# A change to a kernel

A Trainium2 kernel in raw Bass. Each change is traced through the code before it is run; then its result is given, and at the end why.

## The inputs

From the reference program:

~~~python
D_MODEL = 1024
BATCH = 1
SEQ = 512
DEPTH = 1
N_META = 16
EPS = 1e-6
D_FF = 2816
MLA_HEADS = 8
MLA_Q_RANK = 256
MLA_KV_RANK = 128
MLA_NOPE = 64
MLA_ROPE = 32
MLA_V = 64
ROPE_THETA = 10000.0
Q_BLOCK = 128
GDN_HEADS = 8
GDN_DK = 64
GDN_DV = 64
CONV_K = 4
CHUNK = 64
SPLITS = (MLA_Q_RANK, MLA_KV_RANK, MLA_ROPE,
          GDN_HEADS * GDN_DK, GDN_HEADS * GDN_DK, GDN_HEADS * GDN_DV,
          GDN_HEADS, GDN_HEADS, GDN_HEADS * GDN_DV,
          D_MODEL, D_MODEL)
D_IN = sum(SPLITS)
GDN_CONV_CH = 2 * GDN_HEADS * GDN_DK + GDN_HEADS * GDN_DV
HEAD_DIM = 64
D_MIX = D_MODEL
A_HEADS = D_MIX // 2 // HEAD_DIM
A_KV = A_HEADS // 4
B_HEADS = D_MIX // 2 // HEAD_DIM
B_KV = B_HEADS // 4
D_A = A_HEADS * HEAD_DIM
D_B = B_HEADS * HEAD_DIM
KV_A = A_KV * HEAD_DIM
KV_B = B_KV * HEAD_DIM
N_HEADS_TOTAL = A_HEADS + B_HEADS
SWA_WINDOW = 128
ATTN_BLOCK = 128
CMP_LEN = 32
CMP_STRIDE = 16
CMP_HIDDEN = 256
SEL_LEN = 64
SEL_TOPK = 16
NSA_WINDOW = 512
NSA_Q_CHUNK = 32
def setup_inputs(seed=0):
    out = dict(first_inputs(seed))
    for name, value in second_inputs(seed + 1).items():
        if name != "x":
            out[name + "_2"] = value
    return out
def setup_inputs(seed=0):
    import zlib
    import numpy as np
    out = dict(_drawn_inputs(seed))
    spreads = {}
    factors = {'ffn1_norm': 5.821,
     'mix_norm': 4.563,
     'q_norm': 8.0,
     'kv_norm': 8.0,
     'gdn_norm': 7.908,
     'ffn2_norm': 7.483,
     'final_norm': 2.902,
     'b_ada_2': 8.0,
     'norm_gain_2': 5.818,
     'b_nsa_gate_2': 8.0,
     'q_gain_a_2': 8.0,
     'k_gain_a_2': 8.0,
     'sinks_2': 49.783,
     'q_gain_b_2': 8.0,
     'k_gain_cmp_2': 8.0,
     'k_gain_sel_2': 8.0,
     'k_gain_win_2': 8.0,
     'cmp_pos_k_2': 8.0,
     'cmp_pos_v_2': 3.282,
     'w_cmp_k1_2': 5.766,
     'w_cmp_k2_2': 5.322,
     'rel_bias_2': 4.322}
    for name, (base, spread) in spreads.items():
        noise = np.random.default_rng([zlib.crc32(name.encode()), seed]).standard_normal(out[name].shape)
        drawn = base * np.exp(spread * noise) if base else spread * noise
        out[name] = __import__('jax').numpy.asarray(drawn.astype(out[name].dtype))
    for name, factor in factors.items():
        out[name] = (out[name] * factor).astype(out[name].dtype)
    return out
~~~

## The kernel

This version passes the check below. Parts that the changes do not touch are left out, as marked.

~~~python
import math
from contextlib import ExitStack
import numpy as np
import concourse.bass as bass
from concourse import mybir
P = 128
D_MODEL, SEQ, N_META, D_FF = 1024, 512, 16, 2816
EPS = 1e-6
KD = D_MODEL // P
T1 = N_META + SEQ
HT = T1 // 2
NH = 8
FJ = D_FF // P
FH = FJ // 2
QT = SEQ // P
CH = 64
NCH = (T1 + 48) // CH
PAD = NCH * CH - T1
NU = 4 * NCH
# ... lines 20 to 22 left out
LEVELS = 6
NCMP = 31
NEG = -1.0e30
SLOT = 2048
# ... lines 27 to 33 left out
START = {}
_n = 0
for _name, _c, _ in STREAM:
    START[_name] = _n
# ... lines 38 to 46 left out
    COLS[_name] = _n
    _n += _c
NCOLS = _n
TABS = {}
# ... lines 51 to 57 stand in the diff
NTAB = _n
GROUPS = 4 + 3 * QT
def build(nc, io):
    f32, f32r = mybir.dt.float32, mybir.dt.float32r
    ALU, ACT, AX = mybir.AluOpType, mybir.ActivationFunctionType, mybir.AxisListType
    ctx = ExitStack()
    def sem(name):
        return ctx.enter_context(nc.semaphore(name))
# ... lines 66 to 81 left out
    WHI = place("WHI", [P, 2, SLOT], f32r)
    WLO_AT = top[0] + 4 * SLOT
    WLO = place("WLO", [P, 2, SLOT], f32r)
# ... lines 85 to 87 left out
    CST = place("CST", [P, 8])
# ... lines 89 to 96 left out
    def region(start, *items):
        off, out = start, []
        for name, shape, dtype in items:
            out.append(at(name, shape, dtype, off))
            off += size(shape)
            assert off <= 229344, (name, off)
        return out + [off]
# ... lines 104 to 107 left out
    RSTD, SQ, _ = region(a_u, ("RSTD", [P, T1], f32), ("SQ", [P, KD, T1], f32))
    _, _, GH, GL, TANH, SILU, GF, ADA, SILUC, JUNK, SILUT, _ = region(
# ... lines 110 to 113 left out
    GHS, GLS, _ = region(a_u + size([P, T1]) + size([P, 48]), ("GHS", [P, FH, SEQ], f32r), ("GLS", [P, FH, SEQ], f32r))
    REV = TAB[0:16, TABS["oh"]:TABS["oh"] + 383]
    NROW = NCH * CH
    PR, CT, CTT, CHI, CLO, CF, a_w1 = region(
        a_u, ("PR", [P, 4, T1], f32), ("CT", [P, 2, T1], f32), ("CTT", [P, 2, T1], f32),
        ("CHI", [P, 3, T1], f32r), ("CLO", [P, 3, T1], f32r), ("CF", [P, 3, T1], f32))
    RQ, RK, _ = region(a_u + 8 * size([P, T1]) + size([P, 3, T1]), ("RQ", [P, T1], f32), ("RK", [P, T1], f32))
    ROT, a_rot = region(a_u + 4 * size([P, T1]), ("ROT", [P, 4, SEQ], f32))
# ... lines 122 to 132 stand in the diff
    OTH, OTL, a_tr = region(a_ot, ("OTH", [P, 4, SEQ], f32r), ("OTL", [P, 4, SEQ], f32r))
    GSQ, _ = region(a_tr - size([P, 8, T1]), ("GSQ", [P, 8, T1], f32))
    TR, a_prc = region(a_tr, ("TR", [40, 4, NROW], f32))
    EU, _ = region(a_tr, ("EU", U3, f32))
    PRC, GPB, _ = region(a_prc, ("PRC", [P, 12, NROW], f32), ("GPB", [P, NU], f32))
    CT1 = TAB[:, TABS["cos"]:TABS["cos"] + 2 * T1].rearrange("p (a b) -> p a b", a=2)
    GB, IT, VB, SV, SE, a_se = region(
        arena, ("GB", U3, f32), ("IT", U3, f32), ("VB", U3, f32), ("SV", [P, 2, 4, CH], f32),
        ("SE", [P, 4, CH], f32))
    assert a_se <= a_qk
    IX, QX, a_qx = region(WHI_AT + 4 * SLOT, ("IX", U3, f32), ("QX", U3, f32))
    assert a_qx <= WLO_AT + 4 * SEQ
    VTANH, _ = region(arena + 2 * size(U3), ("VTANH", [P, 4, T1], f32))
# ... lines 146 to 149 left out
    VN, _ = region(a_qk + 3 * size(U3), ("VN", [P, 2, 4, CH], f32))
    UL2, UH2, _ = region(a_prc + 12 * size([P, NROW]) - 2 * size([P, KD, SEQ]), ("UL2", [P, KD, SEQ], f32r),
                         ("UH2", [P, KD, SEQ], f32r))
    GOH, GOL, OSQ, OR, ZT, _ = region(
# ... lines 154 to 161 left out
    W1K, _ = region(a_v + 13 * size([P, SEQ]), ("W1K", [P, 16, 256], f32))
    W1V, _ = region(a_oc - size([P, QT, SEQ]) - size([P, 16, 256]), ("W1V", [P, 16, 256], f32))
    XP, _ = region(a_oc - size([P, QT, SEQ]), ("XP", [P, 2, 16, 64], f32))
    HTN, HCT, _ = region(a_oc, ("HTN", [P, 256], f32), ("HCT", [P, 256], f32))
    CPT, _ = region(a_oc, ("CPT", [NCMP, 2, NH, P], f32))
# ... lines 167 to 170 left out
    KSQ, KRS, _ = region(a_psq, ("KSQ", [P, 32], f32), ("KRS", [P, 32], f32))
    PSQ, PRS = (TAB[:, TABS[x]:TABS[x] + 2 * SEQ].rearrange("p (a b) -> p a b", a=2) for x in ("cos", "lvl"))
    CPB, _ = region(a_v, ("CPB", [P, 4 * NH, NCMP], f32))
    YH, YL, _ = region(arena, ("YH", [P, KD, SEQ], f32r), ("YL", [P, KD, SEQ], f32r))
    PB2, PTS2, NM2, RS2, RI2, NMF, _ = region(
        a_oc, ("PB2", [P, 2, 2, SEQ], f32), ("PTS2", [P, 2, 2, SEQ], f32), ("NM2", [P, 12 * NH], f32),
        ("RS2", [P, 12 * NH], f32), ("RI2", [P, 12 * NH], f32), ("NMF", [P, 2, 16], f32))
    OB, YF, _ = region(a_v, ("OB", [P, SEQ], f32), ("YF", [P, SEQ], f32))
    DSB = KEEP[:, 0:SEQ]
    PS = ctx.enter_context(nc.psum_tensor("PS", [P, 8, 512], f32))
    def tab(name, a=0, b=None):
        b = b if b is not None else P
        return TAB[:, TABS[name] + a:TABS[name] + b]
    def col(name, k=0, n=1):
        return COL[:, COLS[name] + k:COLS[name] + k + n]
    IDENT, ONES, BONES = tab("ident"), tab("ones"), tab("bones")
    EPS_AP = CST[:, 0:1]
# ... lines 188 to 210 left out
    def halves(ap):
        return ap.rearrange("p (a b) -> p a b", a=2)
# ... lines 213 to 216 left out
    hi_rdy, lo_rdy = sem("weights_hi_ready"), sem("weights_lo_ready")
    mm_done, evac = sem("chunk_multiplied"), sem("chunk_evacuated")
# ... lines 219 to 230 left out
    uq_ps, q_act, kn_ps, k_act, kr_rdy, rot_rdy, kr_in = (sem(x) for x in (
        "q_tile_in_psum", "q_nope_copied", "k_tile_in_psum", "k_nope_copied", "k_rope_ready", "q_rope_read", "k_rope_products"))
    s_ps, max_rdy, exp_rdy = sem("scores_in_psum"), sem("max_ready"), sem("exp_ready")
    pt_ps, pt_rdy, pv_done = sem("probs_t_in_psum"), sem("probs_t_ready"), sem("values_done")
# ... lines 235 to 237 left out
    l_sq, l_ss, l_r = sem("qk_conv_squared"), sem("qk_conv_summed"), sem("qk_conv_logs")
# ... lines 239 to 260 left out
    kc_ps, kc_f, kc_sq, kc_ss, kc_r, kc_rdy = (sem(x) for x in (
        "cmp_kv_psum", "cmp_kv_copied", "cmp_k_squared", "cmp_k_summed", "cmp_k_rstd", "cmp_k_ready"))
    cs_ps, cs_z, cs_e, cs_p, ct_ps, ct_ev, co_ps, co_rdy = (sem(x) for x in (
        "cmp_scores", "cmp_shifted", "cmp_exp", "cmp_probs", "cmp_probs_t", "cmp_probs_t_ready",
# ... lines 265 to 272 stand in the diff
        "far_min_ready"))
    U0, I0, G0 = 4 * NH, 4 * QT, QT
    class Chain:
        def __init__(self, eng, s):
# ... lines 277 to 288 left out
        after = chunk_width(ORDER[at_ + 1], 0) if at_ + 1 < len(ORDER) else 0
# ... lines 290 to 330 left out
    def spans(c0, w):
        return [(c0, w)] if w <= 512 else [(c0, w // 2), (c0 + w // 2, w // 2)]
    def pieces(w):
        return [(0, w, 0)] if w <= 512 else [(0, HT, 512 - HT), (HT, HT, 0)]
    def head_pairs():
        out = []
        for qi in range(QT):
            for b, kind in enumerate(("A", "sel", "win")):
# ... lines 339 to 341 left out
                    out.append(dict(qi=qi, b=b, kind=kind, j=j, first=first, w=w, near=min(w, 2 * P),
                                    group=3 * qi + b, last=j == 3))
        return out
    PAIRS = head_pairs()
# ... lines 346 to 351 stand in the diff
            return PS[:, 2 * p:2 * p + 2, :].rearrange("p a b -> p (a b)")[:, a:b]
        return PS[:, 2 * (i % 2) + p, a:b]
    block = ctx.enter_context(nc.Block())
    @block.sync
    def _(sp):
# ... lines 357 to 362 left out
        def load(name):
            def body(n, j, turn, slot, nxt):
                if isinstance(n, int) and n == 0:
                    return
                if not isinstance(n, int) or n >= 2:
                    sp.wait_ge(lo_rdy, n)
# ... lines 369 to 376 left out
        def spread_rows():
            sp.wait_ge(gt_d, 6)
            sp.dma_start(io["rows"][0], RW[B8, 0, :]).then_inc(row_st, 16)
            sp.dma_start(io["rows"][1], RW[A8, 1, :]).then_inc(row_st, 16)
            sp.wait_ge(row_st, 32)
            for i, (t, landed) in enumerate(((EU, kx_ld), (QX, qx_ld))):
                if i:
                    sp.wait_ge(kn_ps, 4)
# ... lines 385 to 397 left out
        for j in range(4):
            sp.wait_ge(evac, n0 + j + 1)
            sp.dma_start(io["out"][2 * j:2 * j + 2].rearrange("k p t -> p k t"),
                         H[:, 2 * j:2 * j + 2, N_META:T1]).then_inc(out_st, 16)
        sp.wait_ge(out_st, 64)
    @block.gpsimd
    def _(pool):
# ... lines 405 to 413 left out
        pool.wait_ge(mm_done, START["uq"])
# ... lines 415 to 441 left out
    def _(pe):
        mm = nc.tensor.matmul
        def mm3(out, slot, c, hi, lo, first, last, w=P):
            mm(out, WHI[:, slot, c:c + w], hi, start=first, stop=False)
            mm(out, WLO[:, slot, c:c + w], hi, start=False, stop=False)
            return mm(out, WHI[:, slot, c:c + w], lo, start=False, stop=last)
# ... lines 448 to 468 left out
        def ffn(f, c0, w):
            hi, lo = parts(3 * f)
            gh, gl = hidden(f)
            for half in range(2):
                def up(n, j, turn, slot, nxt):
# ... lines 474 to 479 left out
                    for k in range(KD):
                        if isinstance(n, int) and n == 0:
                            pe.wait_ge(lo_rdy, 1 + k // (KD // 2))
# ... lines 483 to 490 left out
                    last.then_inc(mm_done, 1)
                def down(n, j, turn, slot, nxt):
                    pe.wait_ge(lo_rdy, n + 2)
# ... lines 494 to 499 left out
                    last.then_inc(mm_done, 1)
# ... lines 501 to 516 left out
        def project(v, inside=None):
            c0, w = NORMS[v]
            hi, lo = parts(v)
            def body(n, j, turn, slot, nxt):
                pe.wait_ge(lo_rdy, n + 2)
# ... lines 522 to 524 left out
                for k in range(KD):
# ... lines 526 to 532 left out
                    for t in range(2):
                        for b, (a, m, c) in enumerate(pieces(w)):
                            last = mm3(PS[:, 4 * slot + (2 if w > 512 else 1) * t + b, c:c + m], slot,
                                       (t * KD + k) * P, hi[:, k, a:a + m], lo[:, k, a:a + m],
                                       k == 0, k == KD - 1)
                last.then_inc(mm_done, 1)
# ... lines 539 to 541 left out
            if j in (3, 5):
                pe.wait_ge(c_r, j // 2)
            into(n, j, turn, slot, nxt)
        stream(pe, "w1", with_latents, straight=True)
# ... lines 546 to 592 stand in the diff
                   IDENT[:, 32:P].rearrange("p (i c) -> p i c", i=3)[:, :, 0:NH], start=True, stop=True)
            for t in range(4):
                last = mm(PS[:, 6, P + NCH * t:P + NCH * (t + 1)],
                          TAB[R8, TABS["sel"] + t * P:TABS["sel"] + (t + 1) * P],
# ... lines 597 to 611 left out
                    last = mm(bank(2), cvu(1, u, p), i64, start=True, stop=True)
            last.then_inc(pr_ps, 1)
        def latent_attention():
            n = len(LATENT)
# ... lines 616 to 624 stand in the diff
                    for p in range(2):
                        h = x["j"] + 4 * p
                        if 0 < i < WIDE:
                            pe.wait_ge(exp_rdy, 2 * (i - 1) + p + 1)
                        q = QH[0:96, h, P * x["qi"]:P * (x["qi"] + 1)]
# ... lines 630 to 654 stand in the diff
                    x, s = LATENT[i - 3], (i - 3) % 2
                    pe.wait_ge(pt_rdy, i - 2)
                    pe.wait_ge(pc_rdy1, i - 2)
                    if i == 3:
# ... lines 659 to 674 stand in the diff
                    pe.wait_ge(ri_rdy, g + 1)
                    pe.wait_ge(pt_rdy, i - 1)
                    for j in range(4):
                        for p in range(2):
                            f = RI1[:, NH * g + 2 * j + p:NH * g + 2 * j + p + 1].to_broadcast([P, CH])
                            last = mm(PS[CH * p:CH * (p + 1), 7, P * j:P * (j + 1)], f, IDENT, start=True, stop=True)
                    last.then_inc(den_ps, 1)
        def pair_attention():
            n = len(PAIRS)
            for i in range(n + 3):
                if i < n:
                    x, s = PAIRS[i], i % 2
                    if i >= 2:
                        pe.wait_ge(exp_rdy, U0 + 2 * (i - 1))
# ... lines 689 to 698 left out
                    last.then_inc(s_ps, 1)
                if 0 <= i - 2 < n:
                    x, s = PAIRS[i - 2], i % 2
                    for p in range(2):
                        pe.wait_ge(exp_rdy, U0 + 2 * (i - 2) + p + 1)
                        if i >= 3:
                            pe.wait_ge((pt_rdy, pc_rdy1)[p], I0 + i - 2)
# ... lines 706 to 708 left out
                        last.then_inc(pt_ps, 1)
                if 0 <= i - 2 < n and PAIRS[i - 2]["last"]:
                    g = PAIRS[i - 2]["group"]
                    pe.wait_ge(ri_rdy, G0 + g + 1)
                    if g:
                        pe.wait_ge(den_rdy, G0 + g)
# ... lines 715 to 719 left out
                if 0 <= i - 3 < n:
                    x, s = PAIRS[i - 3], (i - 3) % 2
                    pe.wait_ge(pt_rdy, I0 + i - 2)
                    pe.wait_ge(pc_rdy1, I0 + i - 2)
# ... lines 724 to 726 left out
                    for t in range(tiles_):
                        for p in range(2):
                            rows = slice(CH * p, CH * (p + 1))
                            v = VT[:, x["first"] + t, P * x["b"] + CH * p:P * x["b"] + CH * (p + 1)]
                            last = mm(PS[rows, 6, P * x["j"]:P * (x["j"] + 1)], v,
# ... lines 732 to 738 stand in the diff
        pe.wait_ge(pt_rdy, len(LATENT))
        pe.wait_ge(pc_rdy1, len(LATENT))
        pe.wait_ge(o_free, QT)
        for b in range(1, NB):
# ... lines 743 to 757 left out
        for g in range(NB // SIDE):
            for lv in range(LEVELS):
# ... lines 760 to 774 left out
                for x in range(SIDE if lv else 0):
                    b = SIDE * g + x
                    pe.wait_ge(ab_rdy, SIDE * ((LEVELS - 1) * g + lv - 1) + x + 1)
# ... lines 778 to 789 left out
            for x in range(SIDE):
                b = SIDE * g + x
                pe.wait_ge(t_rdy, SIDE * (LEVELS * (g + 1) - 1) + x + 1)
# ... lines 793 to 804 left out
        for n in range(NCH):
# ... lines 806 to 808 left out
            for t in range(4):
                for p in range(2):
                    rows, u, _ = tiles(t, p, 0)
# ... lines 812 to 815 left out
            if n < NCH - 1:
                for t in range(4):
                    for p in range(2):
                        rows, u, _ = tiles(t, p, 0)
# ... lines 820 to 824 left out
            for t in range(4):
                for p in range(2):
                    rows, u, _ = tiles(t, p, 0)
# ... lines 828 to 1003 left out
    def _(act):
        A = nc.scalar.activation
        chain = Chain(act, act_chain)
# ... lines 1007 to 1014 left out
        def rstd(out, sums, d, scale=1.0, eps=0):
# ... lines 1016 to 1019 left out
        def row_factors(v):
            c0, w = NORMS[v]
            act.wait_ge(ss_done, TURN[v])
            if v == 0:
                r = RSTD[:, :].rearrange("p (b e n) -> p e b n", b=2, e=2)
                for e in range(2):
                    last = A(r[:, e, :, :], PS[:, e:4:2, e * HT:e * HT + T1 // 4], ACT.Ln, bias=CST[:, 0:1],
                             scale=1.0 / D_MODEL)
# ... lines 1028 to 1068 left out
        A(first_half(WHI, 0), first_half(RAW, 0), ACT.Copy).then_inc(hi_rdy, 1)
# ... lines 1070 to 1072 left out
        A(first_half(WHI, 1), first_half(RAW, 1), ACT.Copy).then_inc(hi_rdy, 1)
# ... lines 1074 to 1080 left out
        A(SILUT[:, :], SILUC[:, :], ACT.Tanh, scale=0.5).then_inc(ct_rdy, 1)
        ready_for_rstd()
        ffn(0, 0, T1)
        def conv_tanh(c):
            for t in (2 * c - 4, 2 * c - 3):
# ... lines 1086 to 1088 left out
                A(CTT[:, t % 2, :], CT[:, t % 2, :], ACT.Tanh, scale=0.5).then_inc(cv_t, 1)
        def conv_squares(c):
            t = 2 * c - 4
            act.wait_ge(cv_s, t + 2)
            A(GSQ[:, t:t + 2, :], PRC[:, t:t + 2, PAD:], ACT.Square).then_inc(l_sq, 2)
        def latents(j):
# ... lines 1095 to 1098 left out
            if j == 4:
                act.wait_ge(gt_d, 1)
                A(TR[R8, 2:4, :], TR[R8, 2:4, :], ACT.Exp).then_inc(gt_a, 1)
                A(CST[R8, 2:3], COL[R8, COLS["alog"]:COLS["alog"] + 1], ACT.Exp).then_inc(gt_a, 1)
                act.wait_ge(gt_a, 2)
                A(TR[R8, 2:4, :], TR[R8, 2:4, :], ACT.Ln, bias=1.0).then_inc(gt_a, 1)
# ... lines 1105 to 1108 left out
            if j == 5:
                act.wait_ge(c_f, 1)
                A(CHI[:, :, :], CF[:, :, :], ACT.Copy).then_inc(c_hi, 1)
# ... lines 1112 to 1120 left out
        stream(act, "w1", with_conv, straight=True)
        n = START["uq"]
        hi_part(n + 1, 1, (n + 1) // 2, WIDTH["ukv"])
        act.wait_ge(kr_in, 3)
# ... lines 1125 to 1147 stand in the diff
                if 0 <= i - 2 < n:
                    w, s = LATENT[i - 2]["w"], i % 2
# ... lines 1150 to 1159 stand in the diff
                        c = 2 * i + p
                        act.wait_ge(max_rdy, c + 1)
                        A(PB1[:, s, p, 0:x["n"]], scores(i, p, 0, x["n"]), ACT.Exp, bias=NM1[:, c:c + 1],
                          scale=-1.0, accum_out=RS1[:, c:c + 1]).then_inc(exp_rdy, 1)
                if 0 <= i - 2 < n and LATENT[i - 2]["last"]:
                    g = LATENT[i - 2]["g"]
# ... lines 1166 to 1168 left out
                    A(DSB1[:, :], PS[:, 7, :], ACT.Copy).then_inc(den_rdy, 1)
# ... lines 1170 to 1174 left out
                if i == 13:
                    act.wait_ge(px_d, 2)
                    A(EU[:, :, :], EU[:, :, :], ACT.Exp).then_inc(eu_a, 1)
                if i == n + 1:
                    act.wait_ge(px_d, 5)
                    for b in range(NB):
                        A(units(IT, b), units(IX, b), ACT.Exp).then_inc(it_a, 1)
                if 0 <= i - 4 < n and LATENT[i - 4]["last"]:
                    qi = LATENT[i - 4]["qi"]
                    act.wait_ge(ot_f, LATENT[i - 4]["g"] + 1)
                    A(OTH[:, 0:4, P * qi:P * (qi + 1)], OTF1[:, :].rearrange("p (f q) -> p f q", f=4),
                      ACT.Copy).then_inc(ot_hi, 1)
        def pair_attention():
            n = len(PAIRS)
            ys = 0
            for i in range(n + 5):
                if 0 <= i - 2 < n:
                    w = PAIRS[i - 2]["w"]
                    act.wait_ge(pt_ps, U0 + 2 * (i - 2) + 1)
                    if i >= 4:
                        act.wait_ge(pv_done, I0 + i - 3)
                    A(PTS2[:, i % 2, 0, 0:w], PS[:, 4, 0:w], ACT.Copy).then_inc(pt_rdy, 1)
                if 0 <= i - 2 < n and PAIRS[i - 2]["last"]:
# ... lines 1198 to 1201 left out
                    A(DSB, PS[:, 7, :], ACT.Copy).then_inc(den_rdy, 1)
                if i < n:
                    x, s = PAIRS[i], i % 2
                    for p in range(2):
                        c = NH * x["group"] + 2 * x["j"] + p
                        act.wait_ge(max_rdy, U0 + 2 * i + p + 1)
                        if i >= 2:
                            act.wait_ge(pt_ps, U0 + 2 * (i - 2) + p + 1)
                        A(PB2[:, s, p, 0:x["w"]], PS[:, 2 - 2 * s + p, 0:x["w"]], ACT.Exp, bias=NM2[:, c:c + 1],
                          scale=-1.0, accum_out=RS2[:, c:c + 1]).then_inc(exp_rdy, 1)
# ... lines 1212 to 1214 left out
                if 0 <= i - 4 < n and PAIRS[i - 4]["last"] and PAIRS[i - 4]["kind"] != "sel":
# ... lines 1216 to 1219 left out
                    A(YH[:, f:f + 4, P * x["qi"]:P * (x["qi"] + 1)],
                      YF[:, :].rearrange("p (f q) -> p f q", f=4), ACT.Copy).then_inc(ot_hi, 1)
# ... lines 1222 to 1379 left out
    def _(dve):
        V = nc.vector
        chain = Chain(dve, dve_chain)
        TT, STT, TS = V.tensor_tensor, V.scalar_tensor_tensor, V.tensor_scalar
# ... lines 1384 to 1392 left out
        def low(v, k):
            c0, w = NORMS[v]
            dve.wait_ge(uh_rdy, KD * ROUND[v] + k + 1)
            hi, lo = parts(v)
# ... lines 1397 to 1590 left out
        def gate_columns():
# ... lines 1592 to 1600 left out
            TS(GPA[:, 1, :], GPA[:, 1, :], -1.0, -math.log(2.0), ALU.mult, ALU.add).then_inc(gt_d, 1)
            TT(GPA[:, 4, :], GPA[:, 3, :], GPA[:, 0, :], ALU.subtract).then_inc(gt_d, 1)
        def with_conv(n, j, turn, slot, nxt):
# ... lines 1604 to 1621 left out
            if j == 5:
                dve.wait_ge(c_hi, 1)
                TT(CLO[:, :, :], CF[:, :, :], CHI[:, :, :].bitcast(f32), ALU.subtract).then_inc(c_lo, 1)
# ... lines 1625 to 1641 left out
        dve.wait_ge(evac, START["uq"])
        n = START["uq"]
        scale = -float(96) ** -0.5
        cos, sin = tab("cos", 0, T1), tab("sin", 0, T1)
        dve.wait_ge(cv_s, 8)
        dve.wait_ge(uq_ps, 4)
        for r in range(2):
            STT(ROT[:, r, :], PS[:, r, 0:SEQ], scale, cos[:, N_META:T1], ALU.mult, ALU.mult)
            last = STT(ROT[:, 2 + r, :], PS[:, 2 + r, 0:SEQ], scale, sin[:, N_META:T1], ALU.mult, ALU.mult)
        last.then_inc(rot_rdy, 1)
        dve.wait_ge(rot_rdy, 1)
        for h in range(NH):
# ... lines 1654 to 1691 stand in the diff
                    dve.wait_ge(pt_ps, 2 * (i - 2) + 2)
                    if i >= 4:
                        dve.wait_ge(pv_done, i - 3)
                    V.tensor_copy(PTS1[:, i % 2, 1, 0:w], PS[:, 5, 0:w]).then_inc(pc_rdy1, 1)
                value_taps(i)
                if 0 <= i - 5 < n and LATENT[i - 5]["last"]:
                    qi = LATENT[i - 5]["qi"]
                    sl = slice(P * qi, P * (qi + 1))
                    dve.wait_ge(ot_hi, LATENT[i - 5]["g"] + 1)
                    TT(OTL[:, 0:4, sl], OTF1[:, :].rearrange("p (f q) -> p f q", f=4),
                       OTH[:, 0:4, sl].bitcast(f32), ALU.subtract).then_inc(ot_lo, 1)
                if 0 <= i - 3 < n and LATENT[i - 3]["last"]:
                    g = LATENT[i - 3]["g"]
                    dve.wait_ge(pv_done, i - 2)
                    dve.wait_ge(den_rdy, g + 1)
                    TT(OTF1[:, :], PS[:, 6, :], DSB1[:, :], ALU.mult).then_inc(o_free, 1)
                    dve.wait_ge(o_free, g + 1)
                    dve.sem_inc(ot_f, 1)
        def pair_attention():
            n = len(PAIRS)
            fars = ys = 0
            def tiles4(ap):
                return ap.rearrange("p (f q) -> p f q", f=4)
            for i in range(n + 6):
# ... lines 1716 to 1727 stand in the diff
                        z = PS[:, 2 - 2 * s + p, w - near:w]
                        first = NSINK[:, h:h + 1] if x["kind"] == "A" else NMF[:, p, fars - 1:fars] if w > near else 3.0e38
                        bias = DT[:, (h if x["kind"] == "A" else 8 + h), 2 * P - near:2 * P]
                        V.tensor_tensor_reduce(z, z, bias, 1.0, first, ALU.add, ALU.min, NM2[:, c:c + 1])\
# ... lines 1732 to 1742 left out
                if 0 <= i - 1 < n and PAIRS[i - 1]["last"]:
# ... lines 1744 to 1746 left out
                    dve.wait_ge(exp_rdy, U0 + 2 * i)
# ... lines 1748 to 1756 left out
                if 0 <= i - 2 < n:
                    w = PAIRS[i - 2]["w"]
                    dve.wait_ge(pt_ps, U0 + 2 * (i - 2) + 2)
                    if i >= 4:
                        dve.wait_ge(pv_done, I0 + i - 3)
                    V.tensor_copy(PTS2[:, i % 2, 1, 0:w], PS[:, 5, 0:w]).then_inc(pc_rdy1, 1)
# ... lines 1763 to 1769 left out
                if 0 <= i - 3 < n and PAIRS[i - 3]["last"]:
                    x = PAIRS[i - 3]
                    g, qi = x["group"], x["qi"]
                    dve.wait_ge(pv_done, I0 + i - 2)
                    dve.wait_ge(den_rdy, G0 + g + 1)
# ... lines 1775 to 2076 left out
        dve.sem_inc(evac, 1)
        next_lo(n + 1, (n + 1) % 2, WIDTH["wi"])
        dve.wait_ge(mm_done, n + 2)
# ... lines 2080 to 2087 left out
        dve.wait_ge(mm_done, n + 1)
# ... lines 2089 to 2091 left out
        def last_product(n, j, turn, slot, nxt):
            next_lo(n, slot, nxt)
            dve.wait_ge(mm_done, n + 1)
# ... lines 2095 to 2105 left out
def tables():
    t = np.zeros((P, NTAB), np.float32)
    def put(name, a):
        t[:a.shape[0], TABS[name]:TABS[name] + a.shape[1]] = a
# ... lines 2110 to 2121 left out
    put("mB", np.where(dist >= 0, 0, -NEG))
    n = np.arange(NCMP)
    ok = np.stack([(16 * n[None] + 31) <= (P * q + p[:, None]) for q in range(QT)], 1).reshape(P, -1)
    put("cneg", np.where(ok, 0, NEG))
    put("c01", ok.astype(np.float32))
    s, c = (p % CH)[:, None], np.arange(CH)[None]
    put("i64", (s == c).astype(np.float32))
    put("mlater", np.where(c >= s, 0, NEG))
    hs = np.zeros((P, 4, NH), np.float32)
# ... lines 2131 to 2136 stand in the diff
    for h in range(NH):
        sel[h, P * (h // 2) + CH * (h % 2):P * (h // 2) + CH * (h % 2 + 1)] = 1
    sel[32:40] = sel[64:72] = sel[0:8]
    put("sel", sel)
    d = 255 - np.arange(383)
    nn = np.maximum(d, 0)
    nf = np.maximum(nn, 1).astype(np.float32)
    large = 16 + (np.log(nf / np.float32(16)) / np.float32(np.log(8.0)) * np.float32(16)).astype(np.int32)
# ... lines 2145 to 2155 left out
def lay_out(x):
# ... lines 2157 to 2179 left out
    uq = x["w_uq"][0].reshape(256, NH, 96)
    rope = uq[:, :, 64:96]
    swap = np.concatenate([rope[:, :, 16:32], rope[:, :, 0:16]], axis=2)
    a["uq"] = tiled(np.concatenate([uq[:, :, 0:64].reshape(256, 512), rope.reshape(256, 256),
                                    swap.reshape(256, 256)], axis=1)).transpose(1, 0, 2).reshape(1, P, SLOT)
    ukv = x["w_ukv"][0].reshape(P, NH, 128)
# ... lines 2186 to 2205 left out
    def put(name, v):
        c[:, COLS[name]:COLS[name] + v.shape[1]] = v
# ... lines 2208 to 2211 left out
    for name, key in (("gdn", "gdn_norm"), ("qa", "q_gain_a_2"), ("qb", "q_gain_b_2"), ("ka", "k_gain_a_2"),
                      ("ks", "k_gain_sel_2"), ("kw", "k_gain_win_2"), ("kc", "k_gain_cmp_2")):
        put(name, np.tile(x[key][0], 2)[:, None])
# ... lines 2215 to 2222 left out
def program(nc, shapes):
# ... lines 2224 to 2226 left out
    io["rows"] = nc.dram_tensor("rows", [2, NH, NCH * CH], mybir.dt.float32).ap()
# ... lines 2228 to 2239 left out
~~~

## The check

Each version is built for the chip and then run in the instruction-level simulator with its race detector on. The run must end, and the outputs must be finite and agree with the reference within bounds. A version can fail by a data race, a semaphore race, a deadlock, NaN or inf, wrong values, a read of memory that it has not written, or a refusal by the build. The simulator fills memory that was never written with NaN and refuses most reads of bytes that still belong to an earlier tile.

## Change 1, to the kernel above

~~~diff
--- before.py
+++ after.py
@@ -51,7 +51,7 @@
 _n = 0
 for _name, _c in [("ident", 128), ("ones", 128), ("bones", 128), ("cos", T1), ("sin", T1),
                   ("mA", 256), ("mB", 256), ("cneg", 4 * NCMP), ("c01", 4 * NCMP), ("i64", CH),
-                  ("mlater", CH), ("hs", 4 * NH), ("lvl", LEVELS * CH), ("sel", 4 * 128),
+                  ("mlater", CH), ("hs", 4 * NH), ("hm", NH), ("lvl", LEVELS * CH), ("sel", 4 * 128),
                   ("oh", 383)]:
     TABS[_name] = _n
     _n += _c
@@ -122,11 +122,12 @@
     KROT = PR
     QH, KH, a_qk = region(arena, ("QH", [96, NH, SEQ], f32), ("KH", [96, NH, T1], f32))
     assert a_qk <= a_u
-    VM, PB1, PTS1, PTM, DSB1, OTF1, NM1, RS1, RI1, NMF1, a_at1 = region(
+    VM, PB1, PTS1, PTM, PM, DSB1, OTF1, NM1, RS1, RI1, NMF1, a_at1 = region(
         a_qk, ("VM", [P, 5, SEQ], f32), ("PB1", [P, 2, 2, T1], f32), ("PTS1", [P, 2, 2, SEQ], f32),
-        ("PTM", [N_META, 2, 2, P], f32), ("DSB1", [P, SEQ], f32), ("OTF1", [P, SEQ], f32),
+        ("PTM", [P, P], f32), ("PM", [P, 2, NH, N_META], f32), ("DSB1", [P, SEQ], f32), ("OTF1", [P, SEQ], f32),
         ("NM1", [P, 4 * NH], f32), ("RS1", [P, 4 * NH], f32), ("RI1", [P, 4 * NH], f32),
         ("NMF1", [P, 4 * NH], f32))
+    CHM, ZERO, _ = region(a_qk, ("CHM", [P, 2, P], f32r), ("ZERO", [P, P], f32r))
     RW, GPA, a_rw = region(a_at1, ("RW", [P, 3, NROW], f32), ("GPA", [P, 5, NU], f32))
     a_ot = arena + 74752
     assert a_rw <= a_ot and a_w1 <= a_ot and a_rot <= a_at1
@@ -265,8 +266,8 @@
         "cmp_o_psum", "cmp_o_ready"))
     out_st, cs_n = sem("out_stored"), sem("cmp_probs_scaled")
     sink_s, se_rdy = sem("sink_shifted"), sem("state_decayed")
-    vm_rdy, fm_rdy, row_st, kx_ld, qx_ld, px_d = (sem(x) for x in (
-        "value_tile_copied", "latent_far_min_ready", "gate_rows_stored", "k_rows_spread",
+    kv_rdy, row_st, kx_ld, qx_ld, px_d = (sem(x) for x in (
+        "key_or_value_copied", "gate_rows_stored", "k_rows_spread",
         "q_rows_spread", "exponents_shifted"))
     pc_rdy1, ri_rdy, den_ps, den_rdy, ob_rdy, far_rdy = (sem(x) for x in (
         "pair_probs_copied_1", "factors_ready", "factors_t_psum", "factors_t_ready", "branch_sum_ready",
@@ -346,6 +347,8 @@
     LATENT = [dict(g=g, qi=QT - 1 - g, j=j, w=P * (QT - g), n=N_META + P * (QT - g), last=j == 3)
               for g in range(QT) for j in range(4)]
     WIDE = sum(x["n"] > SEQ for x in LATENT)
+    def scored(i, p):
+        return 2 * i + p + 1 if i < WIDE else WIDE + i + 1
     def scores(i, p, a, b):
         x = LATENT[i]
         if x["n"] > SEQ:
@@ -546,47 +549,52 @@
         pe.wait_ge(evac, START["uq"] - 1)
         pe.wait_ge(lo_rdy, START["uq"] + 2)
         pe.wait_ge(c_lo, 1)
-        for t in (4, 5, 6, 7, 2, 3, 0, 1):
-            if t == 2:
-                pe.wait_ge(evac, START["uq"])
-                pe.wait_ge(l_sq, 8)
-                for b, (a, m) in enumerate(spans(0, T1)):
-                    for g in range(4):
-                        for i in range(2):
-                            last = mm(PS[32 + 32 * i:40 + 32 * i, 4 + b, 0:m], tab("hs", NH * g, NH * (g + 1)),
-                                      GSQ[:, 4 * i + g, a:a + m], start=g == 0, stop=g == 3)
-                last.then_inc(l_ss, 1)
-            elif t == 0:
-                pe.wait_ge(l_r, 2)
+        def up_query(t):
             for k in range(2):
                 last = mm3(PS[:, (t + 4) % 8, 0:SEQ], 0, (2 * t + k) * P, CHI[:, k, N_META:T1],
                            CLO[:, k, N_META:T1], k == 0, k == 1)
             last.then_inc(uq_ps, 1)
+        def up_key(t, b0):
+            for b, (a, m) in enumerate(spans(0, T1)):
+                last = mm3(PS[:, b0 + b, 0:m], 1, t * P, CHI[:, 2, a:a + m], CLO[:, 2, a:a + m], True, True)
+            last.then_inc(kn_ps, 1)
+        def up_value(t, b):
+            out = PS[:, b, 0:SEQ]
+            a = N_META + P * (t - 1)
+            hi, lo = (c[:, 2, a:a + P] for c in (CHI, CLO)) if t else (CHM[:, i, :] for i in range(2))
+            mm(out, hi, WHI[:, 1, SEQ:2 * SEQ], start=True, stop=False)
+            mm(out, lo, WHI[:, 1, SEQ:2 * SEQ], start=False, stop=False)
+            mm(out, hi, WLO[:, 1, SEQ:2 * SEQ], start=False, stop=True).then_inc(kn_ps, 1)
+        for t in (4, 5, 6, 7):
+            up_query(t)
+        pe.wait_ge(evac, START["uq"])
+        for t in (2, 3):
+            up_query(t)
+        pe.wait_ge(l_sq, 8)
+        for b, (a, m) in enumerate(spans(0, T1)):
+            for g in range(4):
+                for i in range(2):
+                    last = mm(PS[32 + 32 * i:40 + 32 * i, 4 + b, 0:m], tab("hs", NH * g, NH * (g + 1)),
+                              GSQ[:, 4 * i + g, a:a + m], start=g == 0, stop=g == 3)
+        last.then_inc(l_ss, 1)
+        pe.wait_ge(lo_rdy, START["ukv"] + 2)
+        pe.wait_ge(rot_rdy, 1)
+        up_key(1, 2)
+        up_key(0, 0)
+        pe.wait_ge(q_act, 4)
+        up_key(3, 6)
+        pe.wait_ge(l_r, 2)
+        for t in (0, 1):
+            up_query(t)
+        pe.wait_ge(kv_rdy, 2)
+        up_key(2, 2)
         pe.wait_ge(uq_ps, 8)
         pe.sem_inc(mm_done, 1)
-        pe.wait_ge(lo_rdy, START["ukv"] + 2)
-        for t in (0, 1, 3, 2):
-            if t == 0:
-                pe.wait_ge(rot_rdy, 1)
-            elif t >= 2:
-                pe.wait_ge(q_act, 4 if t == 3 else 8)
-            for b, (a, m) in enumerate(spans(0, T1)):
-                last = mm3(PS[:, 2 * t + b, 0:m], 1, t * P, CHI[:, 2, a:a + m], CLO[:, 2, a:a + m],
-                           True, True)
-            last.then_inc(kn_ps, 1)
-        for t in range(5):
-            if t % 2 == 0:
-                pe.wait_ge(k_act, t + 2)
-            a = 0 if t == 0 else N_META + P * (t - 1)
-            mm(PS[:, (0, 1, 2, 3, 6)[t], 0:SEQ], CHI[:, 2, a:a + P], WHI[:, 1, SEQ:2 * SEQ], start=True, stop=False)
-            mm(PS[:, (0, 1, 2, 3, 6)[t], 0:SEQ], CLO[:, 2, a:a + P], WHI[:, 1, SEQ:2 * SEQ], start=False, stop=False)
-            mm(PS[:, (0, 1, 2, 3, 6)[t], 0:SEQ], CHI[:, 2, a:a + P], WLO[:, 1, SEQ:2 * SEQ], start=False, stop=True)\
-                .then_inc(kn_ps, 1)
-        pe.wait_ge(kn_ps, 9)
-        pe.sem_inc(mm_done, 1)
+        pe.wait_ge(q_act, 8)
+        for t in (1, 2):
+            up_value(t, 3 + t)
         def per_token():
             pe.wait_ge(gt_d, 6)
-            pe.wait_ge(vm_rdy, 5)
             for m in range(5):
                 w = min(P, NROW - P * m)
                 mm(PS[0:w, 6, 24 * m:24 * m + 24].rearrange("c (i h) -> c i h", i=3), RW[:, 0, P * m:P * m + w],
@@ -616,9 +624,7 @@
             for i in range(n + 3):
                 if i < n:
                     x, s = LATENT[i], i % 2
-                    if i == 0:
-                        pe.wait_ge(vm_rdy, 4)
-                    elif i == WIDE:
+                    if i == WIDE:
                         pe.wait_ge(exp_rdy, 2 * WIDE - 1)
                     elif i > WIDE:
                         pe.wait_ge(exp_rdy, 2 * (i - 1))
@@ -630,25 +636,37 @@
                         for k0, k1 in ((0, min(x["n"], SEQ)), (SEQ, x["n"])):
                             if k1 > k0:
                                 last = mm(scores(i, p, k0, k1), q, KH[0:96, h, k0:k1], start=True, stop=True)
-                    last.then_inc(s_ps, 1)
+                        if i < WIDE or p:
+                            last.then_inc(s_ps, 1)
+                if i == 0:
+                    pe.wait_ge(k_act, 2)
+                    for t in (3, 4):
+                        up_value(t, 3 + t)
                 if i == 1:
+                    pe.wait_ge(kv_rdy, 6)
+                    up_value(0, 4)
+                    pe.wait_ge(kv_rdy, 8)
                     per_token()
+                    pe.wait_ge(kn_ps, 9)
+                    pe.sem_inc(mm_done, 1)
                 if 0 <= i - 2 < n:
                     x, s = LATENT[i - 2], i % 2
                     for p in range(2):
                         pe.wait_ge(exp_rdy, 2 * (i - 2) + p + 1)
-                        if i >= 3:
+                        if i == 2:
+                            pe.wait_ge(kv_rdy, 10)
+                        else:
                             pe.wait_ge((pt_rdy, pc_rdy1)[p], i - 2)
                         for t in range(x["qi"] + 1):
                             last = nc.tensor.transpose(PS[:, 4 + p, t * P:(t + 1) * P],
                                                        PB1[:, s, p, N_META + t * P:N_META + (t + 1) * P], IDENT)
-                        if p == 0:
-                            last.then_inc(pt_ps, 1)
-                    if x["g"]:
-                        pe.wait_ge(den_rdy, x["g"])
-                    for p in range(2):
-                        last = nc.tensor.transpose(PS[0:N_META, 7, P * p:P * (p + 1)], PB1[:, s, p, 0:N_META], IDENT)
-                    last.then_inc(pt_ps, 1)
+                        last.then_inc(pt_ps, 1)
+                        if p == 0 and x["last"]:
+                            pe.wait_ge(pc_rdy1, i - 2)
+                            if x["g"]:
+                                pe.wait_ge(den_rdy, x["g"])
+                            nc.tensor.transpose(PS[:, 7, 0:P], PM[:, x["g"] % 2, :, :].rearrange("q h m -> q (h m)"),
+                                                IDENT)
                 if i == n + 1:
                     qk_products(0)
                 if 0 <= i - 3 < n:
@@ -659,16 +677,19 @@
                         pe.wait_ge(gp_ev, 2)
                     if x["j"] == 0 and x["g"]:
                         pe.wait_ge(o_free, x["g"])
+                    if x["j"] == 0:
+                        mm(PS[:, 6, :], ZERO[:, :], ZERO[:, :].unsqueeze(1).to_broadcast([P, 4, P]), start=True,
+                           stop=False)
                     for t in range(x["qi"] + 1):
                         for p in range(2):
                             h = x["j"] + 4 * p
-                            mm(PS[CH * p:CH * (p + 1), 6, P * x["j"]:P * (x["j"] + 1)],
-                               VM[:, 1 + t, CH * h:CH * (h + 1)], PTS1[:, s, p, t * P:(t + 1) * P],
-                               start=t == 0, stop=False)
-                    for p in range(2):
-                        h = x["j"] + 4 * p
-                        last = mm(PS[CH * p:CH * (p + 1), 6, P * x["j"]:P * (x["j"] + 1)],
-                                  VM[0:N_META, 0, CH * h:CH * (h + 1)], PTM[:, s, p, :], start=False, stop=True)
+                            last = mm(PS[CH * p:CH * (p + 1), 6, P * x["j"]:P * (x["j"] + 1)],
+                                      VM[:, 1 + t, CH * h:CH * (h + 1)], PTS1[:, s, p, t * P:(t + 1) * P],
+                                      start=False, stop=False)
+                    if x["last"]:
+                        for j in range(4):
+                            last = mm(PS[:, 6, P * j:P * (j + 1)], VM[:, 0, P * j:P * (j + 1)], PTM[:, :],
+                                      start=False, stop=j == 3)
                     last.then_inc(pv_done, 1)
                 if 0 <= i - 2 < n and LATENT[i - 2]["last"]:
                     g = LATENT[i - 2]["g"]
@@ -732,7 +753,8 @@
                                       PTS2[:, s, p, t * P:(t + 1) * P], start=t == 0, stop=t == tiles_ - 1)
                     last.then_inc(pv_done, 1)
         pe.wait_ge(kr_rdy, NH)
-        pe.wait_ge(k_act, NH)
+        pe.wait_ge(k_act, 4)
+        pe.wait_ge(kv_rdy, 4)
         latent_attention()
         def un(t, u, p):
             return t[CH * p:CH * (p + 1), u, :]
@@ -1125,23 +1147,29 @@
         for h in range(NH):
             A(KH[CH:96, h, :], KROT[CH:96, 0, :], ACT.Copy).then_inc(kr_rdy, 1)
         conv_squares(5)
+        scale = -float(96) ** -0.5
+        def copy_query(i, t):
+            act.wait_ge(uq_ps, 4 + i + 1)
+            for p in range(2):
+                A(QH[0:CH, 2 * t + p, :], PS[CH * p:CH * (p + 1), 4 + t, 0:SEQ], ACT.Copy,
+                  scale=scale).then_inc(q_act, 1)
+        def copy_key(i, t, b):
+            act.wait_ge(kn_ps, i)
+            for p in range(2):
+                A(halves(KH[0:CH, 2 * t + p, :]), PS[CH * p:CH * (p + 1), b:b + 2, 0:HT], ACT.Copy).then_inc(k_act, 1)
+        copy_query(0, 2)
+        copy_query(1, 3)
+        chain(A(CST[:, 3:4], EPS_AP, ACT.Ln))
         act.wait_ge(gt_d, 4)
         act.wait_ge(l_ss, 1)
         for i, rows in enumerate((R8, A8)):
             A(RW[R8, i, PAD:].rearrange("p (b n) -> p b n", b=2), PS[rows, 4:6, 0:HT], ACT.Ln,
               bias=CST[rows, 4 + i:5 + i], scale=64.0 if i == 0 else 1.0).then_inc(l_r, 1)
         chain(A(CST[:, 3:4], EPS_AP, ACT.Exp))
-        scale = -float(96) ** -0.5
-        for i, t in enumerate((2, 3, 0, 1)):
-            act.wait_ge(uq_ps, 4 + i + 1)
-            for p in range(2):
-                A(QH[0:CH, 2 * t + p, :], PS[CH * p:CH * (p + 1), 4 + t, 0:SEQ], ACT.Copy,
-                  scale=scale).then_inc(q_act, 1)
-        for i, t in enumerate((0, 1, 3, 2)):
-            act.wait_ge(kn_ps, i + 1)
-            for p in range(2):
-                A(halves(KH[0:CH, 2 * t + p, :]), PS[CH * p:CH * (p + 1), 2 * t:2 * t + 2, 0:HT],
-                  ACT.Copy).then_inc(k_act, 1)
+        copy_key(3, 3, 6)
+        copy_query(2, 0)
+        copy_query(3, 1)
+        copy_key(4, 2, 2)
         def latent_attention():
             n = len(LATENT)
             for i in range(n + 4):
@@ -1150,10 +1178,11 @@
                     act.wait_ge(pt_ps, 2 * (i - 2) + 1)
                     if i >= 4:
                         act.wait_ge(pv_done, i - 3)
-                    A(PTS1[:, s, 0, 0:w], PS[:, 4, 0:w], ACT.Copy)
+                    last = A(PTS1[:, s, 0, 0:w], PS[:, 4, 0:w], ACT.Copy)
                     act.wait_ge(pt_ps, 2 * (i - 2) + 2)
-                    A(PTM[:, s, :, :], PS[0:N_META, 7, 0:2 * P].rearrange("m (p q) -> m p q", p=2), ACT.Copy)\
-                        .then_inc(pt_rdy, 1)
+                    if LATENT[i - 2]["last"]:
+                        last = A(PTM[:, :], PS[:, 7, 0:P], ACT.Copy)
+                    last.then_inc(pt_rdy, 1)
                 if i < n:
                     x, s = LATENT[i], i % 2
                     for p in range(2):
@@ -1654,38 +1683,71 @@
             rows = slice(32 * (h % 4), 32 * (h % 4) + 32)
             last = TT(QH[CH:96, h, :], ROT[rows, h // 4, :], ROT[rows, 2 + h // 4, :], ALU.add)
         chain(last)
+        for i, t in enumerate((1, 0)):
+            dve.wait_ge(kn_ps, i + 1)
+            for p in range(2):
+                V.tensor_copy(halves(KH[0:CH, 2 * t + p, :]), PS[CH * p:CH * (p + 1), 2 * t:2 * t + 2, 0:HT])\
+                    .then_inc(kv_rdy, 1)
         gate_exponents()
         dve.wait_ge(q_act, NH)
         dve.sem_inc(evac, 1)
         dve.wait_ge(kr_rdy, NH)
-        dve.wait_ge(kn_ps, 5)
-        V.tensor_copy(VM[0:N_META, 0, :], PS[0:N_META, 0, 0:SEQ]).then_inc(vm_rdy, 1)
-        for t in range(1, 5):
-            dve.wait_ge(kn_ps, 5 + t)
-            V.tensor_copy(VM[:, t, :], PS[:, (0, 1, 2, 3, 6)[t], 0:SEQ]).then_inc(vm_rdy, 1)
-        dve.wait_ge(vm_rdy, 5)
-        dve.sem_inc(evac, 1)
+        for i, c in enumerate((CHI, CLO)):
+            last = V.tensor_copy(CHM[:, i, :].rearrange("k (r m) -> k r m", r=NH),
+                                 c[:, 2, 0:N_META].bitcast(f32).unsqueeze(1).to_broadcast([P, NH, N_META]))
+        last.then_inc(kv_rdy, 1)
+        def value_tile(t):
+            if t:
+                dve.wait_ge(kn_ps, 4 + t)
+                V.tensor_copy(VM[:, t, :], PS[:, 3 + t, 0:SEQ]).then_inc(kv_rdy, 1)
+            else:
+                dve.wait_ge(kn_ps, 9)
+                TT(VM[:, 0, :].rearrange("r (j p d) -> r p j d", j=4, p=2),
+                   PS[:, 4, 0:SEQ].rearrange("r (p j d) -> r p j d", p=2, j=4),
+                   tab("hm", 0, NH).rearrange("r (p j) -> r p j", p=2).unsqueeze(3).to_broadcast([P, 2, 4, CH]),
+                   ALU.mult).then_inc(kv_rdy, 1)
         def latent_attention():
             n = len(LATENT)
+            value_tile(1)
             for i in range(n + 6):
                 if i < n:
                     x, s = LATENT[i], i % 2
                     w = x["n"]
-                    both = PS[:, 0:4:2, 0:w - P] if w > SEQ else PS[:, 2 * s:2 * s + 2, 0:w - P]
-                    dve.wait_ge(s_ps, i + 1)
-                    V.tensor_reduce(NMF1[:, 2 * i:2 * i + 2], both, AX.X, ALU.min).then_inc(fm_rdy, 1)
-                    dve.wait_ge(fm_rdy, i + 1)
-                    for p in range(2):
+                    def minima(p):
                         c = 2 * i + p
                         z = scores(i, p, w - P, w)
+                        dve.wait_ge(far_rdy, scored(i, p))
                         V.tensor_tensor_reduce(z, z, tab("mB", P, 2 * P), 1.0, NMF1[:, c:c + 1], ALU.add, ALU.min,
                                                NM1[:, c:c + 1]).then_inc(max_rdy, 1)
+                    if i < WIDE:
+                        for p in range(2):
+                            c = 2 * i + p
+                            dve.wait_ge(s_ps, scored(i, p))
+                            V.tensor_reduce(NMF1[:, c:c + 1], scores(i, p, 0, w - P), AX.X, ALU.min).then_inc(far_rdy, 1)
+                            minima(p)
+                    else:
+                        dve.wait_ge(s_ps, scored(i, 1))
+                        V.tensor_reduce(NMF1[:, 2 * i:2 * i + 2], PS[:, 2 * s:2 * s + 2, 0:w - P], AX.X, ALU.min)\
+                            .then_inc(far_rdy, 1)
+                        for p in range(2):
+                            minima(p)
+                if i == 0:
+                    value_tile(2)
+                    value_tile(3)
+                if 0 <= i - 1 < n:
+                    x = LATENT[i - 1]
+                    dve.wait_ge(exp_rdy, 2 * i)
+                    V.tensor_copy(PM[:, x["g"] % 2, x["j"]:NH:4, :], PB1[:, (i - 1) % 2, :, 0:N_META])
                 if 0 <= i - 1 < n and LATENT[i - 1]["last"]:
                     g = LATENT[i - 1]["g"]
                     sums = RS1[:, NH * g:NH * (g + 1)]
                     dve.wait_ge(exp_rdy, 2 * i)
                     V.reciprocal(RI1[:, NH * g:NH * (g + 1)], sums).then_inc(ri_rdy, 1)
                 if i == 1:
+                    value_tile(4)
+                    value_tile(0)
+                    dve.wait_ge(kv_rdy, 10)
+                    dve.sem_inc(evac, 1)
                     gate_columns()
                 if 0 <= i - 2 < n:
                     w = LATENT[i - 2]["w"]
@@ -1716,12 +1778,12 @@
                 if i < n:
                     x, s = PAIRS[i], i % 2
                     w, near = x["w"], x["near"]
-                    dve.wait_ge(s_ps, I0 + i + 1)
+                    dve.wait_ge(s_ps, I0 + WIDE + i + 1)
                     if w > near:
                         V.tensor_reduce(NMF[:, :, fars], PS[:, 2 - 2 * s:4 - 2 * s, 0:w - near], AX.X, ALU.min)\
                             .then_inc(far_rdy, 1)
                         fars += 1
-                        dve.wait_ge(far_rdy, fars)
+                        dve.wait_ge(far_rdy, I0 + WIDE + fars)
                     for p in range(2):
                         h = x["j"] + 4 * p
                         c = NH * x["group"] + 2 * x["j"] + p
@@ -2131,6 +2193,7 @@
     for i in range(4):
         hs[0:CH, i, 2 * i] = hs[CH:P, i, 2 * i + 1] = 1
     put("hs", hs.reshape(P, 4 * NH))
+    put("hm", (p[:, None] // N_META == np.arange(NH)[None]).astype(np.float32))
     put("lvl", np.concatenate([((s // (2 << l) == c // (2 << l)) & (s // (1 << l) % 2 == 0)
                                 & (c // (1 << l) % 2 == 1)).astype(np.float32) for l in range(LEVELS)], 1))
     sel = np.zeros((72, 4 * P), np.float32)
~~~

### Trace

1. The hunks in order.
- TABS gains "hm", NH = 8 columns.
- PTM becomes [P, P], PM [P, 2, NH, 16] is new, and CHM [P, 2, P] and ZERO [P, P] are placed by a second `region` starting at `a_qk`.
- Semaphores `vm_rdy` and `fm_rdy` go, `kv_rdy` comes, and `far_rdy` gains latent increments.
- `scored(i, p)` is added.
- The PE projection order changes. Query tiles use banks 4-7, keys use pairs 2/3, 0/1, 6/7, 2/3, and values use banks 4-7 and 4 again.
- Latent scores increment per head in wide steps. The meta-token transposes become one per group, in bank 7, and the value product opens bank 6 with a ZERO product.
- ACT copies fewer keys, and copies PTM once per group.
- DVE copies keys 1 and 0, builds CHM, evacuates values and gathers PM.
- The pair waits shift to `I0 + WIDE + ...`, and `tables()` puts "hm".

2. Projection banks. `up_query(4..7)` fills 0-3, and (2, 3) fill 6, 7. The sums use 4/5. `up_key(1, 2)` and `up_key(0, 0)` follow `rot_rdy` 1, so DVE has read banks 0-3. `up_key(3, 6)` follows `q_act` 4, the copies of query tiles 2 and 3. Query tiles 0 and 1 into 4, 5 follow `l_r` 2, which is the reader of the sums. `up_key(2, 2)` follows `kv_rdy` 2, both copies of key tile 1. Values 1 and 2 into 4, 5 follow `q_act` 8. Every reuse has its reader's count.

3. Could the new order deadlock? ACT runs `copy_query` for counts 5 and 6, then waits for `gt_d` 4 and `l_ss` 1. DVE needs `kn_ps` 1 and 2 before `gate_exponents()`. PE issues those keys before it waits for `l_r`, and the key 3 product needs only `q_act` 4, already available. The chain advances. The code of the ukv low-part load is left out; only its wait `lo_rdy >= START["ukv"] + 2` is visible.

4. Counts on `kv_rdy`: keys give 4, CHM gives 5, value 1 gives 6, values 2 and 3 give 7 and 8, value 4 gives 9, value 0 gives 10. `up_value(0, 4)` waits for 6, so CHM exists and bank 4 has been read. `per_token()` uses bank 6 after 8. The first transposes into 4 and 5 wait for 10. All agree. `kn_ps` gives 4 keys, values 1-4 at 5-8, and value 0 at 9, as `value_tile` waits.

5. Are score counts consistent? WIDE is 4, for n = 528. At i = 0 the counts are 1 and 2, at i = 3 they are 7 and 8, at i = 4 `scored(4, 1)` = 10 while PE has made only 8 + 1 = 9?
`scored` for i >= WIDE returns `WIDE + i + 1`, which is 4 + 4 + 1 = 9. The 10 was a slip. At i = 15 it is 20. `far_rdy` ends at 8 + 12 = 20 as well. The pair offsets `I0 + WIDE` = 16 + 4 = 20 match both.

6. Meta-token path layout. PM stores heads j and j+4 through `x["j"]:NH:4`, 16 columns each, so its transpose has row 16h + m. CHM repeats the 16 latents NH times, so value row 16h + m holds token m. "hm" keeps row r where r // 16 == h. The output view (j p d) against input (p j d) puts head j + 4p at column 128j + 64p. That matches the accumulator layout. The TT has one PSUM input, which VectorE permits, and three free dimensions.

7. Is PM complete before its transpose? For pair 3, PE at i = 5 waits `pc_rdy1` 3. DVE makes that in its trip 4, after the PM copy of pair 3 in the same trip. PB1 reuse: ACT's pair 2 exponential waits for `max_rdy`, raised by DVE after the pair 0 PM copy of trip 1. PM's two group slots and PTM, rewritten after `pv_done` counts, raise no visible hazard.

8. Now ZERO. The new line is `CHM, ZERO, _ = region(a_qk, ("CHM", [P, 2, P], f32r), ("ZERO", [P, P], f32r))`. CHM takes bytes 0-1023 past `a_qk`, ZERO takes 1024-1535. VM also starts at `a_qk`, and VM[:, 0, :] takes 512 * 4 = 2048 bytes, 0-2047. Thus ZERO is exactly VM[:, 0, 256:384].

9. Who writes ZERO? The DVE loop over (CHI, CLO) writes only CHM. No hunk has a memset or copy to ZERO, and ZERO first gets a name in this diff. Even bytes zeroed here beforehand would not last: `value_tile(0)` writes all of `VM[:, 0, :]` at DVE trip 1.

10. The first read is PE trip i = 3, j = 0: `mm(PS[:, 6, :], ZERO[:, :], ZERO[:, :].unsqueeze(1).to_broadcast([P, 4, P]), start=True, stop=False)`. PE waited for `kv_rdy` 10 at i = 2, so value tile 0 has certainly landed. The order is fixed, so this is no data race. The bytes are VM's.

11. Could their product still be zero? Columns 256:384 are j = 2: head 2 on rows 32-47, head 6 on rows 96-111. The product is V2'V2 and V6'V6 on the diagonal blocks, nonzero. `start=True` writes it to bank 6 and sets the written bits, and the Trainium skill's PSUM page says later matmuls without `first_mm` add onto such elements. Each following product has `start=False`, so the excess would stay in all four quarters. `OTF1` would then scale and keep it. If the read is allowed, the latent output is finite and wrong for every group.

12. CHM shares the same bytes as VM tile 0, and is this the same fault? Its last reader is `up_value(0, 4)`, and `value_tile(0)` waits `kn_ps` 9, so that overlay closes.

13. Weighing. Bank order, counts and the meta-token layout hold. The certain fault is that ZERO is read without ever being written, while its bytes hold VM's value tile. The read itself comes at PE trip 3, before any output comparison. The simulator refuses most reads of bytes belonging to an earlier tile, so a refused read is the expected first failure. Wrong values are the alternative if aliases in raw Bass are not tracked. No schedule avoids it.

Verdict before the run: it reads memory that it has not written, or goes out of bounds (chance of passing: 4 in 100).

### Result

The version read memory that it had not written, or went out of bounds.

~~~text
RuntimeError: Attempt to read data for sbuf tensor ZERO_105 (id: 62) accessed memory that's potentially conflicting with
  - VM_93 (line 68, 
~~~

## Trying a fix

Steps 8 to 10 found this: the cut message's `ZERO_105` is the operand without a writer, and `VM_93` the owner of its bytes. A repair that keeps the opening product must supply true zeros to open bank 6; disjoint `IDENT` columns do so without new storage or a new wait.

~~~diff
--- before.py
+++ after.py
@@ -128,5 +128,5 @@
         ("NM1", [P, 4 * NH], f32), ("RS1", [P, 4 * NH], f32), ("RI1", [P, 4 * NH], f32),
         ("NMF1", [P, 4 * NH], f32))
-    CHM, ZERO, _ = region(a_qk, ("CHM", [P, 2, P], f32r), ("ZERO", [P, P], f32r))
+    CHM, _ = region(a_qk, ("CHM", [P, 2, P], f32r))
     RW, GPA, a_rw = region(a_at1, ("RW", [P, 3, NROW], f32), ("GPA", [P, 5, NU], f32))
     a_ot = arena + 74752
@@ -679,6 +679,6 @@
                         pe.wait_ge(o_free, x["g"])
                     if x["j"] == 0:
-                        mm(PS[:, 6, :], ZERO[:, :], ZERO[:, :].unsqueeze(1).to_broadcast([P, 4, P]), start=True,
-                           stop=False)
+                        mm(PS[:, 6, :], IDENT[:, 0:1].to_broadcast([P, P]),
+                           IDENT[:, CH:P].unsqueeze(1).to_broadcast([P, NH, CH]), start=True, stop=False)
                     for t in range(x["qi"] + 1):
                         for p in range(2):
~~~

The stationary operand is nonzero only in row 0, and the moving columns 64 to 127 of `IDENT` are zero in row 0, so every product is exactly zero and `start=True` still opens all of bank 6. Both operands are already read by earlier transposes. The risks are a refused broadcast shape and a later fault in the meta-token path, which the stopped run never reached; the counts traced there agree, so a pass is likelier. Chance of passing: 77 in 100.

The patched version passed the check.

The pass confirms that `IDENT` columns 0 and 64 to 127 can open bank 6, and that no second fault that the check finds stood behind the read. It does not prove each hunk alone, and the patched version was not run on a chip. The patch cures the fault and gives up the ZERO tile. The forecast's "which the stopped run never reached" is too wide: the refused read already waited for `kv_rdy` 10, so `value_tile(0)` had run. A tile on separate bytes, written with zeros, would also do.

## Why change 1 failed

The rule that decides is the check's: the simulator refuses most reads of bytes that another tensor holds or that were never written, this matmul's read of `ZERO` among them. Before the change nothing needed a zero operand to open bank 6. Each head's first product opened its own part with `start=t == 0`, and its meta-token product came before the next quarter opened.

A chip would be harmed (not run): the product of head 2's and head 6's meta-token values is nonzero in general, `start=True` writes it over bank 6, and every later product of the group has `start=False`. The Trainium skill's PSUM page says those add where the written bit is set, so finite wrong sums would result.

The trace in hindsight. The forecast before the first run was right. Steps 8, 9 and 10 decided it, and they hold. Step 1's "Query tiles use banks 4-7" holds only for tiles 0 to 3; tiles 4 to 7 use banks 0 to 3, as step 2 has it. The 10 in step 5 was corrected there: `scored(4, 1)` is 9. The result settles step 13's doubt whether the alias is tracked: it is. The finite wrong values of step 11 stay not run. The patched version keeps the counts of steps 4 and 5 and the CHM overlay of step 12. Step 3 left the ukv low-part load open, on left-out code.

To carry over. When a change adds a constant operand, find the line that writes it and compare its byte range with every tensor written between that write and its last read. A name such as ZERO fills nothing.
